# A change to a kernel

A Trainium2 kernel in raw Bass. Each change is traced through the code before it is run; then its result is given, and at the end why.

## The inputs

From the reference program:

~~~python
D_MODEL = 1024
BATCH = 1
SEQ = 512
DEPTH = 2
GRID_W = 64
CTX_LEN = 256
N_MIXERS = 4
Q_BLOCK = 128
ROPE_THETA = 10000.0
NORM_EPS = 1e-6
CONV_WIDTH = 31
CONV_PAD = CONV_WIDTH // 2
GQA_HEADS = 16
GQA_KV_HEADS = 4
GQA_GROUP = GQA_HEADS // GQA_KV_HEADS
GQA_HEAD_DIM = D_MODEL // GQA_HEADS
POOL_WINDOWS = (2, 4, 8, 16)
POOL_GROUP = D_MODEL // len(POOL_WINDOWS)
MLA_HEADS = 16
MLA_NOPE = 64
MLA_ROPE = 32
MLA_V = 64
MLA_QK = MLA_NOPE + MLA_ROPE
MLA_Q_LORA = 768
MLA_KV_LORA = 256
D_FF = 4 * D_MODEL
N_CONV = (DEPTH + 3) // N_MIXERS
N_GQA = (DEPTH + 2) // N_MIXERS
N_POOL = (DEPTH + 1) // N_MIXERS
N_MLA = DEPTH // N_MIXERS
DEPTH_2 = 1
EPS = 1e-6
CHUNK = 128
GM_GROUPS = 8
GM_GROUP_DIM = 64
GM_WIDTH = GM_GROUPS * GM_GROUP_DIM
WINDOW = 128
Q_HEADS = 8
KV_HEADS = 2
Q_PER_KV = Q_HEADS // KV_HEADS
HEAD_DIM = 64
ATTN_WIDTH = Q_HEADS * HEAD_DIM
KV_WIDTH = KV_HEADS * HEAD_DIM
REL_BUCKETS = 32
REL_MAX_EXACT = REL_BUCKETS // 2
REL_MAX_DIST = 128
TOP_K = 2
def setup_inputs(seed=0):
    out = dict(first_inputs(seed))
    for name, value in second_inputs(seed + 1).items():
        if name != "x":
            out[name + "_2"] = value
    return out
def setup_inputs(seed=0):
    import zlib
    import numpy as np
    out = dict(_drawn_inputs(seed))
    spreads = {}
    factors = {'ctx': 2.958,
     'norm1_g': 3.973,
     'conv_b_dw': 4.95,
     'conv_ln_g': 2.813,
     'conv_ln_b': 4.475,
     'gqa_q_norm': 8.0,
     'gqa_k_norm': 8.0,
     'attn_norm_g_2': 3.785,
     'gm_v_norm_g_2': 6.774,
     'gm_b_spatial_2': 4.823,
     'attn_sinks_2': 45.508,
     'ffn_norm_g_2': 3.121,
     'router_group_b_2': 4.605,
     'router_expert_b_2': 21.621}
    for name, (base, spread) in spreads.items():
        noise = np.random.default_rng([zlib.crc32(name.encode()), seed]).standard_normal(out[name].shape)
        drawn = base * np.exp(spread * noise) if base else spread * noise
        out[name] = __import__('jax').numpy.asarray(drawn.astype(out[name].dtype))
    for name, factor in factors.items():
        out[name] = (out[name] * factor).astype(out[name].dtype)
    return out
~~~

## The kernel

This version passes the check below. Parts that the changes do not touch are left out, as marked.

~~~python
from contextlib import ExitStack, contextmanager
import numpy as np
import concourse.bass as bass
from concourse import mybir
F32 = mybir.dt.float32
F32R = mybir.dt.float32r
I32 = mybir.dt.int32
U32 = mybir.dt.uint32
ALU = mybir.AluOpType
ACT = mybir.ActivationFunctionType
AX = mybir.AxisListType
P = 128
D = 1024
KT = D // P
CTX, LAT = 256, 512
# ... lines 16 to 23 left out
N_EXP, E_FF = 16, 512
SLOTS_MAX = N_EXP + (2 * LAT - N_EXP) // P
LIST = SLOTS_MAX + 1
QK_UNITS = 12
AL_OF_POOL = (2, 5)
Y_OF_POOL = (1, 3, 5, 7)
NORMS = 6
# ... lines 31 to 36 stand in the diff
PE_TAPS = (0, 6, 6, 6, 6, 6, 6, 9)
CHUNKS_OF_TILE = ((5, 6, 7), (8, 9), (10, 11), (12, 13), (14, 15), (16,), (17,), (18, 19, 20, 21, 22, 23))
(M_ID, M_MEAN, M_ROT, M_DUP0, M_DUP1, M_TRI, M_ONE, M_FLIP) = range(8)
N_MATS = 8
def shape_constants():
# ... lines 42 to 44 left out
    m[M_MEAN] = 1.0 / D
# ... lines 46 to 64 left out
    half = BUCKETS // 2
# ... lines 66 to 85 left out
    ramp = np.zeros((P, 64), np.float32)
# ... lines 87 to 92 left out
class Program:
    def __init__(self, eng, chain=None, counts="cgqu"):
        self.eng, self.chain, self.counts = eng, chain, counts
        self.n = {"c": 0, "g": 0, "q": 0, "u": 0}
        self.r = {"c": 0, "g": 0, "q": 0, "u": 0}
    def at(self, key, more=0):
        return self.n[key] + more + self.r[key]
    def step(self, ins):
        ins.then_inc(self.chain, 1)
        self.n["c"] += 1
        self.eng.wait_ge(self.chain, self.at("c"))
# ... lines 104 to 106 left out
    def loop(self, count, start=0, **per):
        assert per.get("g", 0) % RING == 0
        per = {k: v for k, v in per.items() if k in self.counts}
        n0, r0 = dict(self.n), dict(self.r)
# ... lines 111 to 122 left out
def _build(nc, ctx, A, out):
    place = [16512]
    def region(nbytes):
        at = place[0]
# ... lines 127 to 129 left out
    def sb(name, shape, dt=F32, at=None):
        size = int(np.prod(shape[1:])) * 4
        size += -size % 32
        return nc.alloc_sbuf_tensor_at(name, shape, dt, offset=region(size) if at is None else at)
# ... lines 134 to 137 left out
    S = Sems()
    x = sb("x", [P, KT, TOK])
    ah_at = region(KT * TOK * 4)
# ... lines 141 to 143 left out
    h_at = region(4 * 4 * TOK * 4)
# ... lines 145 to 156 left out
    e_at = region(20480)
# ... lines 158 to 211 left out
    st2 = sb("st2", [P, 2, 32], at=e_at + 18432)
    sinks = sb("sinks", [P, 8], at=e_at + 18688)
    gst = sb("gst", [P, 16], at=e_at + 18720)
# ... lines 215 to 217 left out
    one_hot = sb("one_hot", [BUCKETS + 1, 3 * P], at=u_at + 12320)
    rel_line = sb("rel_line", [8, 3 * P], at=u_at + 13856)
    bs_rows = sb("bs_rows", [8, P], at=u_at + 15392)
# ... lines 221 to 236 stand in the diff
    rb = sb("rb", [P, 20], at=h_at + 35456)
    ramp = sb("ramp", [P, 64], at=h_at + 35552)
    ids = sb("ids", [P, 4], I32, h_at + 35808)
    lg = sb("lg", [P, 4, 20], at=h_at + 35840)
    rt = sb("rt", [P, 24, 64], at=h_at + 36160)
    pos_i = sb("pos_i", [P, 8], U32, h_at + 42304)
    idx_all = sb("idx_all", [P, LIST], I32, h_at + 42336)
    idx1 = sb("idx1", [P, 1], U32, h_at + 42464)
    meta = sb("meta", [P, 32], I32, h_at + 42496)
# ... lines 246 to 252 left out
    acc = [pb("acc0"), pb("acc1")]
    pa, pbk = pb("pa"), pb("pb")
# ... lines 255 to 257 left out
    yo_d = nc.dram_tensor("expert_rows_dram", [LIST * P, D], F32, kind="Internal").ap()
# ... lines 259 to 261 left out
    def token_cols(bank, c0=0):
# ... lines 263 to 303 left out
    def feed_forward(e, up, down, up_steps=0, beside=None):
        def at(place):
            if beside and place in beside:
                beside[place]()
# ... lines 308 to 314 left out
        with e.loop(3, g=16, q=16, u=24, c=8 * up_steps) as i:
# ... lines 316 to 336 left out
    def load_slot(e, src, k):
        r = e.n["g"] % RING
        e.eng.wait_ge(S["lo_ready"], e.at("q", 1 - RING))
        e.eng.dma_start(raw[r][:, :].rearrange("p (k n) -> p k n", k=k),
                        src.rearrange("(k p) n -> p k n", p=P)).then_inc(S[f"raw_in{r}"], 16)
    def split_high(e):
# ... lines 343 to 345 left out
        e.eng.activation(whi[e.n["q"] % 2][:, :], raw[r][:, :], ACT.Copy).then_inc(S["hi_ready"], 1)
# ... lines 347 to 350 left out
    def split_low(e):
        b = e.n["q"] % 2
        e.eng.wait_ge(S["hi_ready"], e.at("q", 1))
        e.eng.tensor_tensor(wlo[b][:, :], raw[e.n["g"] % RING][:, :], whi[b][:, :].bitcast(F32),
                            ALU.subtract).then_inc(S["lo_ready"], 1)
    def run_group(e, group, first=None, last=None, operand=None, per_tile=1):
        keys = [g[0] for g in group]
        ins = None
# ... lines 359 to 392 left out
        bank = acc[e.n["u"] % 2]
# ... lines 394 to 425 left out
    def free_unit(e, ins, then_read=False):
# ... lines 427 to 436 left out
    def norm_act(e, n, k, segs, k_root, split=True, early=None, affine=None):
        c0 = segs[0][0]
        total = square_sum[n == NORMS - 1]
        for i in range(KT):
            e.eng.wait_ge(S["acc_free"], e.at("u", 2 if n == 0 else 3 - KT + i))
# ... lines 442 to 450 left out
        for i in range(KT):
# ... lines 452 to 460 left out
            e.eng.activation(ah[:, i, c0:TOK], y[:, i, c0:TOK], ACT.Copy).then_inc(S["ah_ready"], 1)
            if k and i == KT - 3:
                early()
    def y_tile(e, i, segs, n, scale, shift):
        for s0, s1, v in segs:
            src, gain, bias = scaled[i % 3][:, s0:s1], msc[:, scale, i:i + 1, v], mod[:, i + shift:i + shift + 1, v]
# ... lines 467 to 471 left out
    def add_squares(e, n, segs):
        c0 = segs[0][0]
        total = square_sum[n == NORMS - 1][:, c0:TOK]
        for i in range(1, KT - 1):
# ... lines 476 to 478 left out
            e.eng.tensor_tensor(total, total, squares[(i - 1) % 2][:, c0:TOK], ALU.add).then_inc(S["sq_added"], 1)
    def spread_mean(e, n, segs, k_root):
        blocks = range(segs[0][0] // P, TOK // P)
        total, last = square_sum[n == NORMS - 1], squares[(KT - 2) % 2]
# ... lines 483 to 499 left out
    def low_tile(e, k, segs, i):
        c0 = segs[0][0]
# ... lines 502 to 528 left out
    def norm_dve(e, stats, segs, k_spread, operand=None, affine=None, gain=None):
        c0 = segs[0][0]
# ... lines 531 to 540 left out
        def by_root(i):
            e.eng.tensor_tensor(scaled[i % 3][:, c0:TOK], x[:, i, c0:TOK], token_cols(pa, c0), ALU.mult
# ... lines 543 to 545 left out
        for i in range(KT):
            if i in AL_OF_POOL:
                e.eng.wait_ge(S["ah_ready"], KT * operand + i + 1)
            else:
# ... lines 550 to 555 stand in the diff
    @block.sync
    def _(sp):
        e = Program(sp, counts="gq")
        sp.dma_start(xin[:, 0:NB_C, :], A["ctx"][0].rearrange("(b p) d -> p b d", p=P)).then_inc(S["x_in"], 16)
        sp.dma_start(xin[:, NB_C:, :], A["x"][0].rearrange("(b p) d -> p b d", p=P)).then_inc(S["x_in"], 16)
        pw1, pw2 = A["conv_w_pw1"][0], A["conv_w_pw2"][0]
        def load_pw(q):
            r = q % RING
            if q >= RING:
                sp.wait_ge(S["lo_ready"], q + 1 - RING)
            if q < 2 * KT:
                at = q // 2 * P + q % 2 * D
                src = pw1[:, at:at + P]
            else:
                src = pw2[:, (q - 2 * KT) * P:(q - 2 * KT) * P + P]
            sp.dma_start(raw[r][:, :].rearrange("p (k n) -> p k n", k=KT),
                         src.rearrange("(k p) n -> p k n", p=P)).then_inc(S[f"raw_in{r}"], 16)
# ... lines 573 to 588 left out
        def load_ff(layer, beside=None):
            up = A["w_ff1"][layer]
            down = A["w_ff2"][layer]
# ... lines 592 to 600 left out
        def prepare_loads():
            operand_done(e, 5)
            sp.wait_ge(S["mask_row"], 1)
            for dst, src in ((rel[0:BUCKETS, :], A["rel_bias_2"]), (one_hot[:, :], A["one_hot"]),
                             (ws_in[:, :, :], A["gm_w_spatial_2"][0].rearrange("g t s -> t g s")),
                             (bs_rows[:, :], A["gm_b_spatial_2"][0]), (group[:, :], A["group"])):
                sp.dma_start(dst, src).then_inc(S["prep_in"], 16)
        def prepare_line():
            sp.wait_ge(S["line_ready"], 1)
            sp.dma_start(rel_t.ap(), rel_line[:, :]).then_inc(S["line_out"], 16)
            sp.wait_ge(S["line_out"], 16)
            sp.dma_start(bias_rev[:, :, :], bass.AP(rel_t, 0, [[1, P], [3 * P, 8], [1, 2 * P]])).then_inc(S["rev_in"], 16)
        load_ff(1, {"after the first chunk": prepare_loads, "after the last up": prepare_line})
        sp.dma_start(gvn[:, :], A["gm_v_norm_g_2"].to_broadcast([P, LAT])).then_inc(S["gains_in"], 16)
        sp.dma_start(sinks[:, :], A["attn_sinks_2"].to_broadcast([P, 8])).then_inc(S["gains_in"], 16)
        w_in = A["w_in_2"][0]
        slots(e, 4, lambda i: load_slot(e, w_in[:, i * P:i * P + P], KT))
        slots(e, 4, lambda i: load_slot(e, w_in[256 * i:256 * i + 256, 512:1024], 2))
        slots(e, 22, lambda i: load_slot(e, w_in[:, bass.ds(i * P + 1024, P)], KT))
        with e.loop(2, g=4, q=4) as i:
            for s in range(2):
                for w in ("w_proj_a_2", "w_proj_b_2"):
                    load_slot(e, A[w][0][:, bass.ds(i * 512 + s * 256, 256)], 4)
# ... lines 624 to 629 stand in the diff
            sp.dma_start(rw[:, :, 4 + 4 * g:8 + 4 * g],
                         A["router_expert_w_2"][0, g].rearrange("(k p) n -> p k n", p=P)).then_inc(S["route_in"], 16)
        sp.dma_start(rb[:, 0:4], A["router_group_b_2"].to_broadcast([P, 4])).then_inc(S["route_in"], 16)
        sp.dma_start(rb[:, 4:20], A["router_expert_b_2"].rearrange("l g e -> l (g e)").to_broadcast([P, 16])
                     ).then_inc(S["route_in"], 16)
        sp.dma_start(ramp[:, :], A["ramp"]).then_inc(S["route_in"], 16)
        sp.dma_start(ids[:, :], A["ids"]).then_inc(S["route_in"], 16)
        sp.dma_start(fgain[:, :], A["final_norm_g_2"].rearrange("(a d) -> a d", a=1).to_broadcast([P, D])
# ... lines 638 to 657 stand in the diff
        sp.wait_ge(S["stored"], 16 * NB_L)
    @block.scalar
    def _(act):
# ... lines 661 to 663 left out
        act.dma_start(mats[:, :, :], A["mats"].rearrange("n p q -> p n q")).then_inc(S["mats_in"], 16)
        act.dma_start(vec_rows[0:96, 0, :], A["b_mod"].rearrange("l (m p) -> (l m) p", p=P)).then_inc(S["consts_in"], 16)
        row = 0
        for name, count in vectors:
            src = A[name].rearrange("(c p) -> c p", p=P) if name == "c_ctx" else \
                A[name].rearrange("l (c p) -> (l c) p", p=P)
            act.dma_start(vec_rows[row:row + 8 * count, 1, :], src).then_inc(S["consts_in"], 16)
# ... lines 671 to 674 left out
        act.dma_start(rope[:, :, :], A["rope"].rearrange("n p t -> p n t")).then_inc(S["consts_in"], 16)
        for n, name in enumerate(("gqa_q_norm", "gqa_k_norm")):
            for h in range(2):
                act.dma_start(qk_gain[HD * h:HD * h + HD, n:n + 1],
                              A[name].rearrange("l (d o) -> (l d) o", o=1)).then_inc(S["consts_in"], 16)
# ... lines 680 to 684 left out
        def copy_row(n, bank):
            act.wait_ge(S["mod_used"], n * 4 + 4)
            act.activation(mod_row[n % 2][:, :], bank, ACT.Copy).then_inc(S["mod_copied"], 1)
# ... lines 688 to 696 left out
        def take_taps(i):
# ... lines 698 to 702 left out
            act.activation(taps[i % 2][:, TAPS:TAPS + 1], cols[:, bias:bias + 1], ACT.Copy).then_inc(S["taps_ready"], 1)
# ... lines 704 to 712 left out
        for i in range(KT):
            act.wait_ge(S["acc_ready"], u0 + 2 * i + 2)
            if i:
                act.wait_ge(S["glu_done"], i)
            act.activation(sig[:, :], token_cols(acc[1]), ACT.Sigmoid).then_inc(S["sig_ready"], 1)
# ... lines 718 to 745 left out
        for i in range(KT):
# ... lines 747 to 750 left out
            act.activation(ah[:, i, :], y[:, i, :], ACT.Copy).then_inc(S["ah_ready"], 1)
# ... lines 752 to 762 left out
        act.dma_start(head_pick[:, :], A["head_pick"]).then_inc(S["heads_in"], 16)
        act.dma_start(head_spread[:, :, :], A["head_spread"]).then_inc(S["heads_in"], 16)
        u0 = e.n["u"]
        def take_q(n):
            rows, t = q_place(n - 2, 1)
            act.wait_ge(S["acc_ready"], u0 + n + 1)
            act.activation(qf[rows, t, :], acc[(u0 + n) % 2][HD:P, 512:1024], ACT.Copy).then_inc(S["q_second"], 1)
        def take_v(j):
            act.wait_ge(S["acc_ready"], u0 + 10 + j + 1)
            act.activation(v_rows[j][:, :], token_cols(acc[(u0 + j) % 2]), ACT.Copy).then_inc(S["v_out"], 1)
        for slot in range(2, 14):
# ... lines 774 to 779 left out
            for n in of_product(slot - 2):
                src, _, width = qk_list[n]
                act.wait_ge(S["acc_free"], u0 + slot - 2 + 3)
# ... lines 783 to 785 left out
                act.activation(qk_square[n % 4][:, 0:width], src, ACT.Square).then_inc(S["qk_squared"], 1)
# ... lines 787 to 803 left out
        for m in range(64):
            n, h = m // 2, m % 2
            if not copied_by_vector(m):
                act.wait_ge(S["turned"], m + 1)
# ... lines 808 to 810 left out
                act.activation(prt[2 * (n // 4 % 2) + h][:, :, qb * P:qb * P + P],
                               pa[:, 0:TOK].rearrange("p (k q) -> p k q", q=P), ACT.Copy).then_inc(S["prt_act"], 1)
# ... lines 813 to 823 left out
        act.wait_ge(S["acc_free"], e.at("u", 6 + 2))
# ... lines 825 to 830 left out
        for j in range(16 + 3):
# ... lines 832 to 835 left out
            if j >= 3:
                act.wait_ge(S["acc_free"], u0 + j - 3 + 3)
# ... lines 838 to 852 left out
        with e.loop(2, g=4, q=4, u=8) as i:
# ... lines 854 to 858 left out
        slots(e, KT, high, units=0)
        e.n["u"] += KT
        norm_act(e, 5, 6, LATENT, 9, split=False)
# ... lines 862 to 878 stand in the diff
                           ).then_inc(S["fin_sq"], 1)
            root(e, 10 + b, fin_s[:, 4 + b:5 + b])
    @block.gpsimd
    def _(pool):
# ... lines 883 to 907 left out
        pool.dma_start(yo_d.rearrange("(j p) d -> p j d", p=P),
                       zero_rows[:, :].unsqueeze(1).to_broadcast([P, LIST, D])).then_inc(S["rows_zeroed"], 16)
# ... lines 910 to 947 left out
        slots(e, KT, low, units=0)
        slots(e, KT, low, units=0)
        add_squares(e, 5, LATENT)
        pool.wait_ge(S["acc_free"], U_TOTAL + 2)
# ... lines 952 to 957 left out
        for n in range(2 * NB_L):
            pool.indirect_dma_start(
                out=list_d, out_offset=bass.IndirectOffsetOnAxis(ap=pos_i[:, n:n + 1], axis=0),
                in_=ids[:, n % NB_L:n % NB_L + 1], in_offset=None).then_inc(S["scattered"], 16)
        pool.wait_ge(S["scattered"], 16 * 2 * NB_L)
        pool.dma_start(idx_all[:, :], list_d.rearrange("(j p) o -> p (j o)", p=P)).then_inc(S["idx_in"], 16)
# ... lines 964 to 971 stand in the diff
            pool.sem_inc(S["gathers"], 1)
            pool.indirect_dma_start(
# ... lines 974 to 980 stand in the diff
                pool.indirect_dma_start(
                    out=ga[2 * n + k][:, :], out_offset=None, in_=yo_d,
                    in_offset=bass.IndirectOffsetOnAxis(ap=pos_i[:, k * NB_L + n:k * NB_L + n + 1], axis=0)
                ).then_inc(S[f"rows_in{n}"], 16)
    @block.vector
    def _(dve):
        e = Program(dve, S["dve_chain"])
        TT, TS, STT = dve.tensor_tensor, dve.tensor_scalar, dve.scalar_tensor_tensor
        dve.sem_inc(S["acc_free"], 2)
        dve.memset(silu_c[:, :, :], 0.0).then_inc(S["pad_zeroed"], 1)
        for b in range(2):
            ins = dve.memset(upb[b][:, :], 0.0)
# ... lines 993 to 999 stand in the diff
        TT(mod_pick[:, :], mats[:, M_ID, 0:2], mats[:, M_ID, HD:HD + 2], ALU.add).then_inc(S["mod_pick_ready"], 1)
        for b in range(NB_C + NB_L):
# ... lines 1002 to 1004 left out
        for n, rows in enumerate((96, 88, 120, 128)):
            ins = dve.tensor_copy(cols[:, P * n:P * n + rows], pbk[:, P * n:P * n + rows])
        ins.then_inc(S["cols_ready"], 1)
        dve.wait_ge(S["cols_ready"], 1)
        def modulation(n0, n, turned):
            dve.wait_ge(S["mod_turned"], n0 + n)
# ... lines 1011 to 1022 left out
        def gated(i):
# ... lines 1024 to 1029 left out
            dve.sem_inc(S["acc_free"], 2)
            e.n["u"] += 2
        def tile_modulation(i):
            first, last = (4 if i == 0 else CHUNKS_OF_TILE[i][0]), CHUNKS_OF_TILE[i][-1]
            at = 512 + 32 * (i % 2)
            modulation(first, last + 1 - first, pa[:, at:at + 8 * (last + 1 - first)])
        def conv_tile(i):
# ... lines 1037 to 1047 left out
            if PE_TAPS[i]:
                dve.wait_ge(S["conv_summed"], i)
                STT(out=csum[1][:, :], in0=here[:, 1:1 + wide], scalar=part[:, 1:2], in1=pbk[:, 0:wide],
                    op0=ALU.mult, op1=ALU.add).then_inc(S["conv_taken"], 1)
# ... lines 1052 to 1056 left out
            for t in range(2, by_vector):
                if t > 3:
                    dve.wait_ge(S["dve_chain"], e.at("c", -1))
                STT(out=csum[t % 2][:, :], in0=here[:, t:t + wide], scalar=part[:, t:t + 1], in1=csum[t % 2][:, :],
                    op0=ALU.mult, op1=ALU.add).then_inc(S["dve_chain"], 1)
# ... lines 1062 to 1066 left out
            TT(cv[:, i, CTX:TOK], csum[0][:, CTX + PAD:], csum[1][:, CTX + PAD:], ALU.add).then_inc(S["cv_ready"], 1)
# ... lines 1068 to 1096 left out
        def mlp(layer, segs, beside=None):
            c0 = segs[0][0]
# ... lines 1099 to 1105 left out
            def down(chunk, j, b):
                for n in (2 * j, 2 * j + 1):
                    bank = take_unit(e)
                    for s0, s1, v in segs:
                        g = layer * 48 + 40 + n
                        ins = STT(out=x[:, n, s0:s1], in0=bank[:, CTX + s0:CTX + s1], scalar=mod[:, g, v:v + 1],
                                  in1=x[:, n, s0:s1], op0=ALU.mult, op1=ALU.add)
                    free_unit(e, ins)
# ... lines 1114 to 1140 left out
        dve.sem_inc(S["acc_free"], 2)
        def scale_pair(n):
            src, at, width = qk_list[n]
# ... lines 1144 to 1152 left out
        for n in range(QK_UNITS):
# ... lines 1154 to 1157 left out
            src = qk_list[n][0]
# ... lines 1159 to 1185 left out
        def take_heads(i, h, low_part):
            rows, t = head_place(i, h)
            o = pbk[HD * h:HD * h + HD, 512 * (i % 2):512 * (i % 2) + LAT]
            hi, lo = ah[rows, t, CTX:TOK], al[rows, t, CTX:TOK]
# ... lines 1190 to 1237 left out
        def keep(dst, n=None):
            bank = take_unit(e)
            src = bank[:, 512:1024]
# ... lines 1241 to 1312 left out
        def take_head2(h):
# ... lines 1314 to 1316 left out
            hi, lo = ah[rows, 4 + h // 2, CTX:TOK], al[rows, 4 + h // 2, CTX:TOK]
            e.step(dve.tensor_copy(hi, o))
            TT(lo, o, hi.bitcast(F32), ALU.subtract).then_inc(S["heads2_taken"], 1)
# ... lines 1320 to 1333 left out
        with e.loop(2, g=4, q=4, u=8, c=8) as i:
# ... lines 1335 to 1356 left out
        for b in range(NB_L):
            bank = take_unit(e)
            free_unit(e, dve.tensor_copy(hn[:, b, :], bank[:, :]), then_read=True)
            dve.sem_inc(S["hn_ready"], 1)
# ... lines 1361 to 1364 left out
        def spread(ap, n):
            return ap.unsqueeze(2).to_broadcast([P, ap.shape[1], n])
# ... lines 1367 to 1386 left out
        e.step(STT(out=el2, in0=oh_1, scalar=NEG, in1=el, op0=ALU.mult, op1=ALU.add))
        first_of_max(oh_2, el2, m2, line(6), rt[:, 7, 0:4])
        TT(rt[:, 0, 16:20], m2, m1, ALU.subtract).then_inc(S["route_args"], 1)
        pick = [rt[:, 11 + k, 0:64].rearrange("p (b n) -> p b n", b=4) for k in range(3)]
        for k, oh in enumerate((oh_1, oh_2)):
            e.step(TT(pick[k].rearrange("p b (g e) -> p b g e", g=4), oh_g.unsqueeze(3).to_broadcast([P, 4, 4, 4]),
                      oh.unsqueeze(2).to_broadcast([P, 4, 4, 4]), ALU.mult))
        TT(pick[2], pick[0], pick[1], ALU.add).then_inc(S["picks_ready"], 1)
        dve.wait_ge(S["route_exp"], 1)
        e.step(dve.tensor_reduce(rt[:, 7, 4:8], line(1), AX.X, ALU.add))
        e.step(TS(rt[:, 7, 8:12], rt[:, 1, 16:20], 1.0, None, ALU.add))
        e.step(dve.reciprocal(rt[:, 7, 12:16], rt[:, 7, 4:8]))
        e.step(dve.reciprocal(rt[:, 7, 16:20], rt[:, 7, 8:12]))
        e.step(TT(wk[:, 0, :], rt[:, 7, 12:16], rt[:, 7, 16:20], ALU.mult))
        e.step(TT(wk[:, 1, :], wk[:, 0, :], rt[:, 1, 16:20], ALU.mult))
# ... lines 1402 to 1454 stand in the diff
                       op0=ALU.mult, op1=ALU.add))
            STT(out=osum[b][:, :], in0=ga[2 * b + 1][:, :], scalar=wk[:, 1, b:b + 1], in1=osum[b][:, :],
                op0=ALU.mult, op1=ALU.add).then_inc(S["osum_ready"], 1)
        add_experts(0)
        for b in range(NB_L):
# ... lines 1460 to 1462 left out
            e.step(TS(fin_s[:, 4 + b:5 + b], fin_s[:, b:b + 1], 1.0 / D, EPS, ALU.mult, ALU.add))
# ... lines 1464 to 1466 left out
                op0=ALU.mult, op1=ALU.mult).then_inc(S["final_ready"], 1)
    @block.tensor
    def _(pe):
# ... lines 1470 to 1477 stand in the diff
        def turn_unit(rows):
            pe.wait_ge(S["acc_free"], e.at("u", 1))
            for k in range(KT):
                ins = pe.transpose(acc[e.n["u"] % 2][:, k * P:k * P + P], rows(k), ident)
            ins.then_inc(S["acc_ready"], 1)
# ... lines 1483 to 1489 left out
        def mod_chunk(n, bank, after_product=False):
# ... lines 1491 to 1517 left out
        def project(i, after=None):
# ... lines 1519 to 1581 left out
        def tile(segs, hi=ah, lo=al, **kw):
            return lambda i: product(e, hi, lo, segs, **kw)
        first_and_rest(FULL, KT, 1)
        def mlp(segs, hidden0, operand, beside=None):
            def down(chunk, j, b):
                if j == 0:
                    pe.wait_ge(S["hid_ready"], chunk * 4 + (hidden0 + 4))
                product(e, hid_hi[b], hid_lo[b], segs, k=4)
# ... lines 1590 to 1691 left out
        def prepare_tables():
            pe.wait_ge(S["prep_in"], 80)
            pe.wait_ge(S["mask_row"], 1)
            pe.matmul(pbk[0:8, 0:3 * P], rel[:, :], one_hot[:, :], start=True, stop=True).then_inc(S["rel_ready"], 1)
# ... lines 1696 to 1724 left out
        pe.wait_ge(S["acc_free"], e.at("u", 1))
# ... lines 1726 to 1728 left out
        pe.wait_ge(S["acc_free"], e.at("u", 2))
# ... lines 1730 to 1732 left out
        with e.loop(4, g=4, q=4, u=4) as i:
# ... lines 1734 to 1781 left out
        with e.loop(2, g=4, q=4, u=8) as i:
# ... lines 1783 to 1787 left out
        slots(e, KT, tile([(0, LAT, 0)], mh, ml, out0=512))
# ... lines 1789 to 1799 left out
        both = rt[:, 13, 0:64].rearrange("p (b n) -> p b n", b=4)
        for b in range(NB_L):
            for c in range(b + 1):
                pe.matmul(pbk[:, 512 + 16 * b:528 + 16 * b], mats[:, M_TRI if c == b else M_ONE, :], both[:, c, :],
                          start=c == 0, stop=c == b)
        for c in range(NB_L):
            ins = pe.matmul(pbk[:, 576:592], mats[:, M_ONE, :], both[:, c, :], start=c == 0, stop=c == NB_L - 1)
# ... lines 1807 to 1845 stand in the diff
         'gm_b_spatial_2', 'attn_sinks_2', 'rel_bias_2', 'w_proj_a_2', 'w_proj_b_2', 'w_out_2',
         'ffn_norm_g_2', 'router_group_w_2', 'router_group_b_2', 'router_expert_w_2', 'router_expert_b_2',
         'expert_w_gate_2', 'expert_w_up_2', 'expert_w_down_2', 'final_norm_g_2']
# ... lines 1849 to 1860 left out
~~~

## The check

Each version is built for the chip and then run in the instruction-level simulator with its race detector on. The run must end, and the outputs must be finite and agree with the reference within bounds. A version can fail by a data race, a semaphore race, a deadlock, NaN or inf, wrong values, a read of memory that it has not written, or a refusal by the build. The simulator fills memory that was never written with NaN and refuses most reads of bytes that still belong to an earlier tile.

## Change 1, to the kernel above

~~~diff
--- before.py
+++ after.py
@@ -31,6 +31,10 @@
 RING = 4
 BUCKETS = 32
 WIN = 128
+E_SLOTS = 12
+SPLIT_DOWN = 2
+E_SPLITS = 8 + SPLIT_DOWN
+E_HIGHS = 5
 C_BMOD, C_VEC, C_TAP_A, C_TAP_B = 0, 128, 256, 384
 (V_N1, V_N1B, V_N2, V_N2B, V_CB, V_LG, V_LB, V_C, V_CC, V_AN, V_FN) = range(11)
 TAP_SPLIT = 15
@@ -221,16 +225,20 @@
     group = sb("group", [8, 4 * P], at=u_at + 15904)
     mh = sb("mh", [P, KT, LAT], F32R, u_at)
     ml = sb("ml", [P, KT, LAT], F32R, e_at)
-    wg = sb("wg", [P, KT, E_FF], at=ah_at)
-    wu = sb("wu", [P, KT, E_FF], at=ah_at + 16384)
-    wd = sb("wd", [P, 4, D], at=ah_at + 32768)
+    expert_pair = [sb(f"expert_pair{r}", [P, 2 * D], at=ah_at + 8192 * r) for r in range(E_SLOTS // 2)]
+    expert_in = [expert_pair[r // 2][:, r % 2 * D:r % 2 * D + D] for r in range(E_SLOTS)]
+    expert_lo = [sb(f"expert_lo{r}", [P, D], F32R, ah_at + 4096 * r) for r in range(E_SLOTS)]
+    expert_hi = [sb(f"expert_hi{b}", [P, D], F32R, e_at + 4096 * b) for b in range(E_HIGHS)]
     ht = sb("ht", [P, NB_L, D], at=raw_at)
     fgain = sb("fgain", [P, D], at=whi_at)
     hn = sb("hn", [P, NB_L, D], at=h_at)
     xg = sb("xg", [P, D], at=h_at + 16384)
-    xgt = sb("xgt", [P, KT, P], at=h_at + 20480)
+    xgt_hi = sb("xgt_hi", [P, KT, P], F32R, h_at + 20480)
+    xgt_lo = sb("xgt_lo", [P, KT, P], F32R, h_at + 43008)
     gate_s = sb("gate_s", [P, E_FF], at=h_at + 24576)
     hidt = sb("hidt", [P, E_FF], at=h_at + 26624)
+    hidT_hi = sb("hidT_hi", [P, 4, P], F32R, h_at + 28672)
+    hidT_lo = sb("hidT_lo", [P, 4, P], F32R, h_at + 47104)
     hidT = sb("hidT", [P, 4, P], at=h_at + 28672)
     yo = sb("yo", [P, D], at=h_at + 30720)
     rw = sb("rw", [P, KT, 20], at=h_at + 34816)
@@ -550,6 +558,34 @@
                 low_tile(e, operand, segs, i).then_inc(S["al_by_vector"], 1)
             if i + 3 < KT:
                 by_root(i + 3)
+    FIRST = (None, 0)
+    def count_of(i, each, more):
+        loop, ahead = i
+        return ahead * each + more if loop is None else loop * each + (ahead * each + more)
+    def next_to(i, more):
+        return (i[0], i[1] + more)
+    def weights_done(i, s):
+        return s + 1 if i is FIRST else count_of(i, E_SLOTS, s - 3)
+    def split_number(i, s):
+        return s if i is FIRST else count_of(i, E_SPLITS, s - SPLIT_DOWN)
+    def high_buffer(i, s):
+        return expert_hi[(s if i is FIRST else 8 + s) % E_HIGHS]
+    def expert_load(e, ex, s):
+        if s < 8:
+            src = A["expert_w_gate_2" if s < 4 else "expert_w_up_2"][0, ex].rearrange("e (p k) n -> p (e k n)", k=KT)
+        else:
+            src = A["expert_w_down_2"][0, ex].rearrange("e (p k) n -> p (e k n)", k=4)
+        e.eng.dma_start(expert_pair[s // 2][:, :], src[:, s % 4 * D:s % 4 * D + 2 * D]
+                        ).then_inc(S[f"expert_in{s // 2}"], 16)
+    def expert_high(e, i, s, n):
+        e.eng.wait_ge(S[f"expert_in{s // 2}"], count_of(i, 16, 16 if s < 8 else 0))
+        if i is not FIRST or n >= E_HIGHS:
+            e.eng.wait_ge(S["weights_used"], weights_done(i, n - E_HIGHS))
+        e.eng.activation(high_buffer(i, n)[:, :], expert_in[s][:, :], ACT.Copy).then_inc(S["expert_hi"], 1)
+    def expert_low(e, i, s, n):
+        e.eng.wait_ge(S["expert_hi"], split_number(i, n) + 1)
+        e.eng.tensor_tensor(expert_lo[s][:, :], expert_in[s][:, :], high_buffer(i, n)[:, :].bitcast(F32), ALU.subtract
+                            ).then_inc(S["expert_lo"], 1)
     U_TOTAL = 6 + 16 + 8 + 96 + 12 + 8 + 96 + 28 + 16 + 8
     ctx.enter_context(nc.allow_non_contiguous_dma(reason="short rows of constants"))
     block = ctx.enter_context(nc.Block())
@@ -624,6 +660,9 @@
                     e.n["g"] += 1
                     e.n["q"] += 1
         slots(e, KT, lambda i: load_slot(e, A["w_out_2"][0][:, bass.ds(i * P, P)], KT))
+        sp.wait_ge(S["acc_ready"], U_TOTAL - KT)
+        for s in range(0, E_SLOTS, 2):
+            expert_load(e, slice(0, 1), s)
         sp.wait_ge(S["acc_ready"], U_TOTAL)
         sp.dma_start(rw[:, :, 0:4], A["router_group_w_2"][0].rearrange("(k p) n -> p k n", p=P)).then_inc(S["route_in"], 16)
         for g in range(4):
@@ -638,20 +677,22 @@
                      ).then_inc(S["route_in"], 16)
         sp.wait_ge(S["hn_ready"], NB_L)
         sp.dma_start(hn_d.rearrange("(b p) d -> p b d", p=P), hn[:, :, :]).then_inc(S["hn_out"], 16)
+        for s in range(0, 8, 2):
+            sp.wait_ge(S["weights_used"], s + 2)
+            expert_load(e, slice(1, 2), s)
         sp.wait_ge(S["meta_ready"], 1)
-        n_blocks = sp.value_load(meta[0:1, LIST:LIST + 1], min_val=2 * LAT // P, max_val=SLOTS_MAX)
-        with sp.Fori(0, n_blocks) as i:
-            ex = sp.value_load(meta[0:1, bass.ds(i, 1)], min_val=0, max_val=N_EXP - 1)
-            sp.wait_ge(S["gate_done"], i + 1)
-            sp.dma_start(wg[:, :, :], A["expert_w_gate_2"][0, bass.ds(ex, 1)].rearrange(
-                "e (p k) n -> p (e k) n", k=KT)).then_inc(S["wg_in"], 16)
-            sp.wait_ge(S["xg_in"], i * 16 + 16)
-            sp.wait_ge(S["up_done"], i + 1)
-            sp.dma_start(wu[:, :, :], A["expert_w_up_2"][0, bass.ds(ex, 1)].rearrange(
-                "e (p k) n -> p (e k) n", k=KT)).then_inc(S["wu_in"], 16)
-            sp.wait_ge(S["down_done"], i + 1)
-            sp.dma_start(wd[:, :, :], A["expert_w_down_2"][0, bass.ds(ex, 1)].rearrange(
-                "e (p k) n -> p (e k) n", k=4)).then_inc(S["wd_in"], 16)
+        more = sp.value_load(meta[0:1, LIST:LIST + 1], min_val=N_EXP - 2, max_val=SLOTS_MAX - 2)
+        def expert_of(i):
+            return bass.ds(sp.value_load(meta[0:1, bass.ds(count_of(i, 1, 0), 1)], min_val=0, max_val=N_EXP - 1), 1)
+        def load_parts(i, parts):
+            ex = expert_of(i)
+            for s in parts:
+                sp.wait_ge(S["weights_used"], weights_done(next_to(i, -1 if s < 8 else 0), s + 1))
+                expert_load(e, ex, s)
+        with sp.Fori(0, more) as i:
+            load_parts((i, 2), range(0, 8, 2))
+            load_parts((i, 1), range(8, E_SLOTS, 2))
+        load_parts((more, 1), range(8, E_SLOTS, 2))
         for b in range(NB_L):
             sp.wait_ge(S["final_ready"], b + 1)
             sp.dma_start(out[0, b * P:b * P + P, :], osum[b][:, :]).then_inc(S["stored"], 16)
@@ -862,17 +903,57 @@
         act.wait_ge(S["route_args"], 1)
         act.activation(rt[:, 1, 0:20], rt[:, 0, 0:20], ACT.Exp).then_inc(S["route_exp"], 1)
         act.sem_inc(S["yo_out"], 16)
+        def rows_high(i):
+            act.wait_ge(S["xg_turned"], count_of(i, 1, 2))
+            act.activation(xgt_hi[:, :, :], pa[:, :].rearrange("p (k q) -> p k q", q=P), ACT.Copy
+                           ).then_inc(S["xgt_hi"], 1)
+        def silu(i):
+            act.wait_ge(S["weights_used"], weights_done(i, 3))
+            if i is not FIRST:
+                act.wait_ge(S["hidt_ready"], count_of(i, 1, 0))
+            act.activation(gate_s[:, :], acc[0][:, 0:E_FF], ACT.Silu).then_inc(S["silu_gate"], 1)
+        def out_half(i, last=3):
+            act.wait_ge(S["weights_used"], weights_done(next_to(i, 1), last))
+            act.wait_ge(S["yo_out"], count_of(i, 16, 16))
+            act.activation(yo[:, 0:512], pbk[:, 0:512], ACT.Copy).then_inc(S["yo_act"], 1)
+        def out_rows(i):
+            act.wait_ge(S["yo_act"], count_of(i, 1, 1))
+            act.wait_ge(S["yo_dve"], count_of(i, 1, 1))
+            act.dma_start(yo_d[bass.ds(count_of(i, P, 0), P), :], yo[:, :]).then_inc(S["yo_out"], 16)
+        def expert_first():
+            expert_high(e, FIRST, 0, 0)
+            rows_high(FIRST)
+            for s in range(1, 8):
+                expert_high(e, FIRST, s, s)
+            silu(FIRST)
+        def expert_pass(i, rows_out):
+            expert_high(e, i, 0, 0)
+            rows_high(i)
+            for s in range(1, 4):
+                expert_high(e, i, s, s)
+            if rows_out:
+                out_half(next_to(i, -2), 11)
+            for s in range(4, 6):
+                expert_high(e, i, s, s)
+            if rows_out:
+                out_rows(next_to(i, -2))
+            for s in range(6, 8):
+                expert_high(e, i, s, s)
+            silu(i)
+            for s in range(8, 8 + SPLIT_DOWN):
+                expert_high(e, i, s, s)
+        expert_first()
+        expert_pass((None, 1), False)
         act.wait_ge(S["meta_ready"], 1)
-        n_blocks = act.value_load(meta[0:1, LIST:LIST + 1], min_val=2 * LAT // P, max_val=SLOTS_MAX)
-        with act.Fori(0, n_blocks) as i:
-            act.wait_ge(S["gate_done"], i + 2)
-            act.activation(gate_s[:, :], acc[0][:, 0:E_FF], ACT.Silu).then_inc(S["silu_gate"], 1)
-            act.wait_ge(S["down_done"], i + 2)
-            act.wait_ge(S["yo_out"], i * 16 + 16)
-            act.activation(yo[:, 0:512], pbk[:, 0:512], ACT.Copy).then_inc(S["yo_act"], 1)
-            act.wait_ge(S["yo_act"], i + 1)
-            act.wait_ge(S["yo_dve"], i + 2)
-            act.dma_start(yo_d[bass.ds(i * P, P), :], yo[:, :]).then_inc(S["yo_out"], 16)
+        more = act.value_load(meta[0:1, LIST:LIST + 1], min_val=N_EXP - 2, max_val=SLOTS_MAX - 2)
+        with act.Fori(0, more) as i:
+            expert_pass((i, 2), True)
+        for n in range(SPLIT_DOWN):
+            expert_high(e, (more, 2), 8 + n, n)
+        out_half((more, 0), 11)
+        out_rows((more, 0))
+        out_half((more, 1))
+        out_rows((more, 1))
         for b in range(NB_L):
             act.wait_ge(S["osum_ready"], b + 1)
             act.activation(ga[2 * b][:, :], osum[b][:, :], ACT.Square, accum_out=fin_s[:, b:b + 1]
@@ -964,8 +1045,8 @@
         pool.wait_ge(S["idx_in"], 16)
         pool.wait_ge(S["hn_out"], 16)
         pool.wait_ge(S["meta_ready"], 1)
-        n_blocks = pool.value_load(meta[0:1, LIST:LIST + 1], min_val=2 * LAT // P, max_val=SLOTS_MAX)
-        with pool.Fori(0, n_blocks + 1) as i:
+        more = pool.value_load(meta[0:1, LIST:LIST + 1], min_val=N_EXP - 2, max_val=SLOTS_MAX - 2)
+        with pool.Fori(0, more + 3) as i:
             pool.tensor_copy(idx1[:, :], idx_all[:, column(i)].bitcast(U32)).then_inc(S["idx_ready"], 1)
             pool.wait_ge(S["idx_ready"], i + 1)
             pool.wait_ge(S["xg_turned"], i + 1)
@@ -974,7 +1055,7 @@
                 out=xg[:, :], out_offset=None, in_=hn_d,
                 in_offset=bass.IndirectOffsetOnAxis(ap=idx1[:, 0:1], axis=0)).then_inc(S["xg_in"], 16)
             pool.wait_ge(S["xg_in"], i * 16 + 16)
-        pool.wait_ge(S["yo_out"], (n_blocks + 1) * 16)
+        pool.wait_ge(S["yo_out"], more * 16 + 48)
         pool.sem_inc(S["gathers"], 1)
         for n in range(NB_L):
             for k in range(2):
@@ -993,7 +1074,6 @@
         e.step(ins)
         e.step(dve.memset(mean_pick[:, :], 0.0))
         dve.memset(mean_pick[:, 5:6], 1.0 / D).then_inc(S["mean_pick_ready"], 1)
-        dve.sem_inc(S["yo_dve"], 1)
         dve.sem_inc(S["heads_taken"], 4)
         dve.sem_inc(S["heads2_taken"], 2)
         dve.wait_ge(S["mats_in"], 16)
@@ -1402,53 +1482,93 @@
         dve.wait_ge(S["ranks_done"], 1)
         n16 = rt[:, 14, 0:16]
         e.step(dve.tensor_copy(n16, pbk[:, 576:592]))
-        e.step(TT(rt[:, 15, 0:64].rearrange("p (n k) -> p n k", k=4), spread(n16, 4),
-                  ramp[:, 48:52].unsqueeze(1).to_broadcast([P, 16, 4]), ALU.is_gt))
+        e.step(TT(rt[:, 15, 0:48].rearrange("p (n k) -> p n k", k=3), spread(n16, 3),
+                  ramp[:, 49:52].unsqueeze(1).to_broadcast([P, 16, 3]), ALU.is_gt))
         nb, even, odd = rt[:, 16, 0:16], rt[:, 16, 16:32], rt[:, 16, 32:48]
-        e.step(dve.tensor_reduce(nb, rt[:, 15, 0:64].rearrange("p (n k) -> p n k", k=4), AX.X, ALU.add))
+        e.step(dve.tensor_reduce(nb, rt[:, 15, 0:48].rearrange("p (n k) -> p n k", k=3), AX.X, ALU.add))
         src, dst = nb, even
         for shift in (1, 2, 4, 8):
             e.step(dve.tensor_copy(dst[:, 0:shift], src[:, 0:shift]))
             e.step(TT(dst[:, shift:16], src[:, shift:16], src[:, 0:16 - shift], ALU.add))
             src, dst = dst, (odd if dst is even else even)
         upto = src
-        base = rt[:, 17, 0:16]
-        e.step(TT(base, upto, nb, ALU.subtract))
-        e.step(TS(base, base, float(P), None, ALU.mult))
+        base, further = rt[:, 17, 0:16], rt[:, 17, 16:32]
+        e.step(TS(base, ramp[:, 0:16], float(P), 16.0 * P, ALU.mult, ALU.add))
+        e.step(TT(further, upto, nb, ALU.subtract))
+        e.step(TT(further, further, ramp[:, 0:16], ALU.subtract))
+        e.step(TS(further, further, float(P), -float(P), ALU.mult, ALU.add))
+        ranks = pbk[:, 512:576].rearrange("p (b n) -> p b n", b=4)
         where = rt[:, 18, 0:64].rearrange("p (b n) -> p b n", b=4)
-        e.step(TT(where, pbk[:, 512:576].rearrange("p (b n) -> p b n", b=4),
-                  base.unsqueeze(1).to_broadcast([P, 4, 16]), ALU.add))
+        beyond = rt[:, 22, 0:64].rearrange("p (b n) -> p b n", b=4)
+        e.step(TS(beyond, ranks, float(P), None, ALU.is_ge))
+        e.step(TT(beyond, beyond, further.unsqueeze(1).to_broadcast([P, 4, 16]), ALU.mult))
+        e.step(TT(where, ranks, base.unsqueeze(1).to_broadcast([P, 4, 16]), ALU.add))
+        e.step(TT(where, where, beyond, ALU.add))
         prod = rt[:, 19, 0:64].rearrange("p (b n) -> p b n", b=4)
         for k in range(2):
             e.step(TT(prod, pick[k], where, ALU.mult))
             e.step(dve.tensor_reduce(rt[:, 20, 4 * k:4 * k + 4], prod, AX.X, ALU.add))
         dve.tensor_copy(pos_i[:, :], rt[:, 20, 0:8]).then_inc(S["pos_ready"], 1)
-        table = rt[:, 0:6, :].rearrange("p a b -> p (a b)").rearrange("p (j n) -> p j n", n=16)
-        e.step(TT(table, upto.unsqueeze(1).to_broadcast([P, LIST, 16]), spread(ramp[:, 16:16 + LIST], 16), ALU.is_le))
-        e.step(dve.tensor_reduce(rt[:, 21, 0:LIST], table, AX.X, ALU.add))
-        e.step(TS(rt[:, 21, 0:LIST], rt[:, 21, 0:LIST], float(N_EXP - 1), None, ALU.min))
-        e.step(dve.tensor_copy(rt[:, 21, LIST:LIST + 1], upto[:, 15:16]))
+        table = rt[:, 0:2, :].rearrange("p a b -> p (a b)").rearrange("p (j n) -> p j n", n=16)
+        e.step(TT(table, upto.unsqueeze(1).to_broadcast([P, LIST - N_EXP, 16]),
+                  spread(ramp[:, 16:16 + LIST - N_EXP], 16), ALU.is_le))
+        e.step(dve.tensor_reduce(rt[:, 21, N_EXP:LIST], table, AX.X, ALU.add))
+        e.step(TS(rt[:, 21, N_EXP:LIST], rt[:, 21, N_EXP:LIST], float(N_EXP - 1), None, ALU.min))
+        e.step(dve.tensor_copy(rt[:, 21, 0:N_EXP], ramp[:, 16:16 + N_EXP]))
+        e.step(TS(rt[:, 21, LIST:LIST + 1], upto[:, 15:16], float(N_EXP - 2), None, ALU.add))
         dve.tensor_copy(meta[:, 0:LIST + 1], rt[:, 21, 0:LIST + 1]).then_inc(S["meta_ready"], 1)
         for b in range(NB_L):
             bank = take_unit(e)
             free_unit(e, dve.tensor_copy(ht[:, b, :], bank[:, :]))
+        def rows_low(i):
+            dve.wait_ge(S["xgt_hi"], count_of(i, 1, 1))
+            TT(xgt_lo[:, :, :], pa[:, :].rearrange("p (k q) -> p k q", q=P), xgt_hi[:, :, :].bitcast(F32), ALU.subtract
+               ).then_inc(S["xgt_ready"], 1)
+        def hidden(i):
+            dve.wait_ge(S["silu_gate"], count_of(i, 1, 1))
+            dve.wait_ge(S["weights_used"], weights_done(i, 7))
+            TT(hidt[:, :], gate_s[:, :], acc[0][:, 512:1024], ALU.mult).then_inc(S["hidt_ready"], 1)
+        def hidden_turned(i):
+            dve.wait_ge(S["hid_turned"], count_of(i, 1, 1))
+            turned = acc[1][:, 0:E_FF].rearrange("p (k q) -> p k q", q=P)
+            if SPLIT_DOWN < 4:
+                dve.tensor_copy(hidT[:, SPLIT_DOWN:, :], turned[:, SPLIT_DOWN:, :])
+            dve.tensor_copy(hidT_hi[:, 0:SPLIT_DOWN, :], turned[:, 0:SPLIT_DOWN, :]).then_inc(S["hidT_high"], 1)
+            dve.wait_ge(S["hidT_high"], count_of(i, 1, 1))
+            TT(hidT_lo[:, 0:SPLIT_DOWN, :], turned[:, 0:SPLIT_DOWN, :], hidT_hi[:, 0:SPLIT_DOWN, :].bitcast(F32),
+               ALU.subtract).then_inc(S["hidT_ready"], 1)
+        def out_half(i, last=3):
+            dve.wait_ge(S["weights_used"], weights_done(next_to(i, 1), last))
+            dve.wait_ge(S["yo_out"], count_of(i, 16, 16))
+            dve.tensor_copy(yo[:, 512:1024], pbk[:, 512:1024]).then_inc(S["yo_dve"], 1)
+        def expert_first():
+            expert_low(e, FIRST, 0, 0)
+            rows_low(FIRST)
+            for s in range(1, 8):
+                expert_low(e, FIRST, s, s)
+            hidden(FIRST)
+        def expert_pass(i, rows_out):
+            expert_low(e, i, 0, 0)
+            rows_low(i)
+            for s in range(1, 4):
+                expert_low(e, i, s, s)
+            if rows_out:
+                out_half(next_to(i, -2), 11)
+            hidden_turned(next_to(i, -1))
+            for s in range(4, 8 + SPLIT_DOWN):
+                expert_low(e, i, s, s)
+            hidden(i)
+        expert_first()
+        expert_pass((None, 1), False)
         dve.wait_ge(S["meta_ready"], 1)
-        n_blocks = dve.value_load(meta[0:1, LIST:LIST + 1], min_val=2 * LAT // P, max_val=SLOTS_MAX)
-        def take_rows(v):
-            dve.wait_ge(S["xg_turned"], v)
-            dve.tensor_copy(xgt[:, :, :], pa[:, :].rearrange("p (k q) -> p k q", q=P)).then_inc(S["xgt_ready"], 1)
-        take_rows(2)
-        with dve.Fori(0, n_blocks) as i:
-            dve.wait_ge(S["silu_gate"], i + 1)
-            dve.wait_ge(S["up_done"], i + 2)
-            TT(hidt[:, :], gate_s[:, :], acc[0][:, 512:1024], ALU.mult).then_inc(S["hidt_ready"], 1)
-            dve.wait_ge(S["hid_turned"], i + 1)
-            dve.tensor_copy(hidT[:, :, :], acc[1][:, 0:E_FF].rearrange("p (k q) -> p k q", q=P)
-                            ).then_inc(S["hidT_ready"], 1)
-            take_rows(i + 3)
-            dve.wait_ge(S["down_done"], i + 2)
-            dve.wait_ge(S["yo_out"], i * 16 + 16)
-            dve.tensor_copy(yo[:, 512:1024], pbk[:, 512:1024]).then_inc(S["yo_dve"], 1)
+        more = dve.value_load(meta[0:1, LIST:LIST + 1], min_val=N_EXP - 2, max_val=SLOTS_MAX - 2)
+        with dve.Fori(0, more) as i:
+            expert_pass((i, 2), True)
+        for n in range(SPLIT_DOWN):
+            expert_low(e, (more, 2), 8 + n, n)
+        out_half((more, 0), 11)
+        hidden_turned((more, 1))
+        out_half((more, 1))
         def add_experts(b):
             dve.wait_ge(S[f"rows_in{b}"], 32)
             e.step(STT(out=osum[b][:, :], in0=ga[2 * b][:, :], scalar=wk[:, 0, b:b + 1], in1=ht[:, b, :],
@@ -1470,8 +1590,7 @@
         e = Program(pe, counts="gqu")
         ident = mats[:, M_ID, :]
         pe.sem_inc(S["split_started"], 2)
-        for name in ("gate_done", "up_done", "down_done", "xg_turned"):
-            pe.sem_inc(S[name], 1)
+        pe.sem_inc(S["xg_turned"], 1)
         pe.wait_ge(S["mats_in"], 16)
         pe.wait_ge(S["mean_pick_ready"], 1)
         pe.wait_ge(S["x_in"], 32)
@@ -1807,39 +1926,67 @@
         ins.then_inc(S["ranks_done"], 1)
         for b in range(NB_L):
             turn_unit(lambda k: x[:, k, CTX + b * P:CTX + b * P + P])
-        pe.wait_ge(S["meta_ready"], 1)
-        n_blocks = pe.value_load(meta[0:1, LIST:LIST + 1], min_val=2 * LAT // P, max_val=SLOTS_MAX)
-        def turn_rows(first, last):
-            for k in range(first, last):
+        pe.wait_ge(S["acc_free"], e.at("u", 2))
+        def turn_rows(i):
+            pe.wait_ge(S["xg_in"], count_of(i, 16, 16))
+            for k in range(KT):
                 ins = pe.transpose(pa[:, k * P:k * P + P], xg[:, :].rearrange("q (p k) -> q k p", k=KT)[:, k, :], ident)
-            if last == KT:
-                ins.then_inc(S["xg_turned"], 1)
-        pe.wait_ge(S["acc_free"], e.at("u", 2))
-        pe.wait_ge(S["xg_in"], 16)
-        turn_rows(0, KT)
-        with pe.Fori(0, n_blocks) as i:
-            pe.wait_ge(S["xgt_ready"], i + 1)
-            for name, w, c0 in (("wg_in", wg, 0), ("wu_in", wu, 512)):
-                pe.wait_ge(S[name], i * 16 + 16)
-                for k in range(KT):
-                    ins = pe.matmul(acc[0][:, c0:c0 + E_FF], xgt[:, k, :], w[:, k, :], start=k == 0, stop=k == KT - 1)
-                ins.then_inc(S["gate_done" if c0 == 0 else "up_done"], 1)
-            pe.wait_ge(S["xg_in"], i * 16 + 32)
-            turn_rows(0, KT // 2)
-            pe.wait_ge(S["hidt_ready"], i + 1)
+            ins.then_inc(S["xg_turned"], 1)
+        def up_slot(i, s):
+            pe.wait_ge(S["expert_lo"], split_number(i, s) + 1)
+            hi, lo = high_buffer(i, s), expert_lo[s]
+            bank = acc[0][:, 512 * (s // 4):512 * (s // 4) + 512]
+            for t in range(2):
+                k = 2 * (s % 4) + t
+                for j, (a, w) in enumerate(((xgt_hi, hi), (xgt_hi, lo), (xgt_lo, hi))):
+                    ins = pe.matmul(bank, a[:, k, :], w[:, 512 * t:512 * t + 512], start=k == 0 and j == 0,
+                                    stop=k == KT - 1 and j == 2)
+            ins.then_inc(S["weights_used"], 1)
+        def turn_hidden(i):
+            pe.wait_ge(S["hidt_ready"], count_of(i, 1, 1))
             for k in range(4):
                 ins = pe.transpose(acc[1][:, k * P:k * P + P],
                                    hidt[:, :].rearrange("q (p k) -> q k p", k=4)[:, k, :], ident)
             ins.then_inc(S["hid_turned"], 1)
-            turn_rows(KT // 2, KT)
-            pe.wait_ge(S["hidT_ready"], i + 1)
-            pe.wait_ge(S["wd_in"], i * 16 + 16)
-            pe.wait_ge(S["yo_dve"], i + 1)
+        def down_slot(i, k, n):
+            if k < SPLIT_DOWN:
+                pe.wait_ge(S["expert_lo"], split_number(i, n) + 1)
+                hi, lo = high_buffer(i, n), expert_lo[8 + k]
+                terms = ((hidT_hi, hi), (hidT_hi, lo), (hidT_lo, hi))
+            else:
+                pe.wait_ge(S[f"expert_in{4 + k // 2}"], count_of(i, 16, 0))
+                terms = ((hidT, expert_in[8 + k]),)
             for half in range(2):
-                for k in range(4):
-                    ins = pe.matmul(pbk[:, 512 * half:512 * half + 512], hidT[:, k, :],
-                                    wd[:, k, 512 * half:512 * half + 512], start=k == 0, stop=k == 3)
-            ins.then_inc(S["down_done"], 1)
+                for j, (a, w) in enumerate(terms):
+                    ins = pe.matmul(pbk[:, 512 * half:512 * half + 512], a[:, k, :], w[:, 512 * half:512 * half + 512],
+                                    start=k == 0 and j == 0, stop=k == 3 and j == len(terms) - 1)
+            ins.then_inc(S["weights_used"], 1)
+        def down(i, n0, taken):
+            pe.wait_ge(S["hidT_ready"], count_of(i, 1, 0))
+            if taken:
+                pe.wait_ge(S["yo_act"], count_of(i, 1, -1))
+                pe.wait_ge(S["yo_dve"], count_of(i, 1, -1))
+            for k in range(4):
+                down_slot(i, k, n0 + k)
+        turn_rows(FIRST)
+        pe.wait_ge(S["xgt_ready"], 1)
+        for s in range(8):
+            up_slot(FIRST, s)
+        turn_rows((None, 1))
+        turn_hidden(FIRST)
+        def expert_pass(i, taken):
+            pe.wait_ge(S["xgt_ready"], count_of(i, 1, 1))
+            for s in range(8):
+                up_slot(i, s)
+            turn_rows(next_to(i, 1))
+            down(i, 8, taken)
+            turn_hidden(i)
+        expert_pass((None, 1), False)
+        pe.wait_ge(S["meta_ready"], 1)
+        more = pe.value_load(meta[0:1, LIST:LIST + 1], min_val=N_EXP - 2, max_val=SLOTS_MAX - 2)
+        with pe.Fori(0, more) as i:
+            expert_pass((i, 2), True)
+        down((more, 2), 0, True)
 _USED = ['x', 'c', 'ctx', 'c_ctx', 'norm1_g', 'norm2_g', 'w_mod', 'b_mod', 'w_ff1', 'w_ff2', 'conv_w_pw1',
          'conv_w_dw', 'conv_b_dw', 'conv_ln_g', 'conv_ln_b', 'conv_w_pw2', 'gqa_w_qkv', 'gqa_q_norm',
          'gqa_k_norm', 'gqa_w_o', 'attn_norm_g_2', 'w_in_2', 'gm_v_norm_g_2', 'gm_w_spatial_2',
~~~

### Trace

1. Hunks in order.
- Constants: 12 slots, 10 splits per pass, 5 high buffers.
- Tiles: `expert_pair`/`expert_lo` share `ah_at`, `expert_hi` is at `e_at`, and high/low row tiles are in the `h_at` region.
- Helpers: counting, load and split functions.
- sync: early loads of expert 0, then expert 1, then a loop of `more`.
- scalar: high parts, Silu, half of `yo`, row stores.
- gpsimd: `more + 3` gathers, final wait `more * 16 + 48`.
- vector: initial `yo_dve` increment removed, new position arithmetic, low parts and hidden tiles.
- tensor: three initial increments removed, new passes over `acc`, `pa`, `pbk`.

2. Space. The 12 slots take 49152 bytes from `ah_at`, exactly the span of the old `wg`, `wu`, `wd` (32768 + 16384). `expert_hi` takes 5 * 4096 = 20480, the size of `region(20480)`. The h region is 4*4*768*4 = 49152 bytes. `meta` ends at 42624, `xgt_lo` covers 43008 to 47104 and `hidT_lo` covers 47104 to 49152, so it fits. `hidT` and `hidT_hi` share bytes, but the first is written in blocks 2:4 and the second in 0:2.

3. Do the early loads destroy live bytes? They follow `acc_ready >= U_TOTAL - KT`, so all products before w_out are complete. The w_out products read `mh` at `u_at` and `ml` at `e_at`. The next norm has `split=False`. Its `y` has no printed address. `prepare_loads` waits for `operand_done(e, 5)` before filling u-region tables, which fits `y` being there rather than in ah/al. The declaration is left out, and no printed line shows a clash.

4. Load layout. Gate gives 8*512 = 4096 contiguous values per partition. s=0 takes 0:2048 and s=2 takes 2048:4096. Slot s holds k = 2*(s%4) and the next, as `up_slot` indexes. Down gives 4*1024, one k per slot. These match.

5. `weights_used`. The first pass gives 8, each later pass 8 up and 4 down. `weights_done((None,1),0)` = 12-3 = 9 and slot 11 gives 20; pass 2 slot 0 gives 21. This agrees with the PE order.

6. High buffers. Split numbers are 0..7, then 10i+s-2: pass 1 starts at 8, pass 2 at 18. The buffer is (8+s)%5, equal to the split number mod 5. Reuse in pass 1, n=0 needs split 3 consumed, count 4; the code waits for 12-8 = 4. Pass 2, n=0 needs split 13, slot 5 of pass 1, count 14; the code waits for 16, which is stricter. n=4 waits for 20, the last down slot of pass 1, issued before any slot of pass 2. Is that a cycle? That down needs splits 8 and 9 of pass 1, already earlier on both engines. No cycle.

7. Loads. Expert 1 parts wait for `weights_used >= s+2`, both slots of the pair. In the loop, item i+2 part s waits for pass i+1 slot s+1. Down parts of item i+1 wait for pass i+1 slots 9 and 11, which consumed item i. Each pair semaphore therefore has one DMA in flight. Waits: up needs 16i+16; down in pass i needs 16i for item i-1. The tail `load_parts((more,1), ...)` supplies the last item. For more=14 the items are 0..15; for more=21 they are 0..22, within `SLOTS_MAX` 23.

8. In-place split. `expert_low` writes the bytes it reads, at the same element addresses, after `expert_hi` proves the ACT read ended. PE waits for `expert_lo`. The F32R operands are written through F32R tiles, and the subtraction reads through `.bitcast(F32)`.

9. Rows. `turn_rows(i)` raises `xg_turned` to i+2, and `rows_high` waits for count i+2. That transpose follows the up slots of item i-1, and the Trainium skill on TensorE says matmuls complete in program order, so overwriting `xgt_hi` is safe. `rows_low` waits for `xgt_hi`, so ACT and DVE do not share `pa` at once. PE overwrites `pa` only after `xgt_ready`. PE transposes items 0..more+2, matching `more + 3` gathers, at most 24 columns.

10. Hidden tiles. `silu(i)` waits for slot 3 and `hidt_ready >= i`; it reads the gate bank while PE fills the other. `hidden(i)` waits for slot 7. PE starts the next pass only after `hidt_ready >= i+1`. Does `hidden_turned(i-1)` overwrite `hidT` under the previous down? In pass 2 it follows `out_half(...,11)`, which waits for count 20. Pass 1 has no earlier down. The unmarked `hidT` copy precedes two incremented DVE instructions on the strict FIFO, the second waiting on the first, before PE sees `hidT_ready`.

11. Output. The pass 2 down waits for `yo_act` and `yo_dve` >= 1, item 0 taken; both counts start from 0 now that the DVE increment is gone. ACT takes item 0 after splits 0..3 of pass 2, whose strictest wait is slot 10 of pass 1. No cycle. `out_half` waits for `yo_out >= 16` for item 0 and 32 for item 1, with 16 preset. The pool's final value is 16 + 16(more+2) = 16more+48.

12. Tail. The two last splits number 10(more+2)-2 and the next, equal to the previous total 8+10(more+1). The last down ends at 12(more+2), and `weights_done((more,2),3)` is that number. PE needs `yo_act >= more+1`, given by `out_half((more,0),11)`, which does not need the last down.

13. Banks. The first down into `pbk` waits for `hidT_ready`, after the DVE rank reads. `acc[0]` reuse follows `acc_free` for both last units. ACT reads `pbk` bank 0 and DVE bank 1. `down_slot` starts one group per bank and never reopens it.

14. Positions. The table is (24-16)*16 = 128 elements in `rt[:,0:2]`; the exponentials there were read by earlier stepped instructions. `beyond` uses row 22 of 24. Taking `ramp[0:16]` as e-16, base = 128e, and `further` adds 128(cum+15-e), so rank 128 lands at 16*128+128cum. That is the extra block `table` assigns. The ramp fill is left out; the `16.0 * P` and the -P terms agree only with that form. Extra blocks are at most 7, so more <= 21. Each TT reads at most one PSUM tensor.

15. Forecast. No count or order fails. The riskiest access is the early DMA into the ah/al bytes, ordered by `sp.wait_ge(S["acc_ready"], U_TOTAL - KT)`; next is `hidT` reuse, closed by `out_half(next_to(i, -2), 11)`. Residual doubt lies in left-out addresses and the ramp. A pass is expected.

Verdict before the run: it passes the check (chance of passing: 80 in 100).

### Result

The version passed the check. It also gave the right result on a Trainium2 chip.

## Why change 1 passed

A near version failed with a data race:

~~~text
RaceCondition: Single-core race (core 0)
READ(hidT_hi_185) without proper synchronization with prior op WRITE(hidT_hi_185) which is DVE instruction #1403, but this READ is only synchronized with DVE instructions through #1395.
Prior Instruction I-6368 : DVE TensorCopy out=[dt.float32r@hidT_hi_185_set:[[512, 128], [1, 256]]] in=[dt.float32@acc1_set:[[1024, 128], [1, 256]]]  update:S[dve_chain]++1
Current Instruction I-6370 : DVE TensorTensor wait:S[dve_chain]>=500 out=[dt.float32r@hidT_lo_186_set:[[512, 128], [1, 256]]] in=[dt.float32@acc1_set:[[1024, 128], [1, 256]], dt.float32@hidT_hi_185_set:[[512, 128], [1, 256]]] op=AluOpType.subtract  update:S[hidT_ready]++1
~~~

From that version to this one:

~~~diff
--- before.py
+++ after.py
@@ -1534,5 +1534,6 @@
             if SPLIT_DOWN < 4:
                 dve.tensor_copy(hidT[:, SPLIT_DOWN:, :], turned[:, SPLIT_DOWN:, :])
-            e.step(dve.tensor_copy(hidT_hi[:, 0:SPLIT_DOWN, :], turned[:, 0:SPLIT_DOWN, :]))
+            dve.tensor_copy(hidT_hi[:, 0:SPLIT_DOWN, :], turned[:, 0:SPLIT_DOWN, :]).then_inc(S["hidT_high"], 1)
+            dve.wait_ge(S["hidT_high"], count_of(i, 1, 1))
             TT(hidT_lo[:, 0:SPLIT_DOWN, :], turned[:, 0:SPLIT_DOWN, :], hidT_hi[:, 0:SPLIT_DOWN, :].bitcast(F32),
                ALU.subtract).then_inc(S["hidT_ready"], 1)
~~~

The fragile place is the read after write inside `hidden_turned`. DVE writes `hidT_hi`, and the subtraction into `hidT_lo` then reads it on the same engine. The Trainium skill's VectorE page says that the DRAIN between two DVE instructions does not make such a read safe, so a wait must order it.

The near version used `e.step`, which waits for `self.at("c")`. The new loop is `with dve.Fori(0, more) as i:`, not `e.loop`, so nothing adds the trip to that count. The body is built once with one constant. The message agrees with this: I-6370 has `wait:S[dve_chain]>=500`. A repeated `update:S[dve_chain]++1` from I-6368 leaves that constant already met on later trips, and calls after the loop are too low as well. That the failing instance is such a trip is likely, since the message gives no trip. It does name the pair: the write is DVE #1403 and the read is covered only through #1395.

The passing lines are `.then_inc(S["hidT_high"], 1)` and `dve.wait_ge(S["hidT_high"], count_of(i, 1, 1))`. Only this copy raises `hidT_high`, once per item. Item 0 waits for 1, item 1 for 2, and item i+1 in the loop for i+2, so each wait needs its own copy. The rule comes from the skill page; the code supplies the count.

The trace in hindsight. The forecast was right. Step 10 came nearest to the decisive place, with "the second waiting on the first", but it did not work out the `hidT_high` count or say why a constant wait would fail in `dve.Fori`. Recounted, the wait is item + 1 against one increment per item, so it holds. The counts in steps 5, 6, 7, 11 and 12 also hold: 20 and 21, 4 and 16, 22 within 23, `more * 16 + 48`, `12(more+2)`. Step 3 rested on an address of `y` that is left out, and step 14 on a ramp fill that is left out. The simulator pass shows no clash and right values for the check's inputs; the chip gave the right result too. The case more = 21 is not shown to have run.

To carry over. When per-item work moves into a plain `Fori`, check that every same-engine read after write has an explicit drain between or waits on a count that contains the loop register, because a helper that counts at build time leaves a constant that later trips already meet.
